# A change to a kernel

A Trainium2 kernel in Tile. Each change is traced through the code before it is run; then its result is given, and at the end why.

## The inputs

From the reference program:

~~~python
D_MODEL = 1024
BATCH = 1
SEQ = 1024
DEPTH = 2
N_A_LAYERS = DEPTH // 2
N_B_LAYERS = DEPTH - N_A_LAYERS
D_FF = 4 * D_MODEL
A_HEADS = 4
A_QK_DIM = D_MODEL // (2 * A_HEADS)
A_V_DIM = D_MODEL // A_HEADS
A_CHUNK = 64
A_Q_COLS = A_HEADS * A_QK_DIM
A_V_COLS = A_HEADS * A_V_DIM
A_IN_COLS = 2 * A_Q_COLS + 2 * A_V_COLS + 2 * A_HEADS
B_HEADS = 8
B_HEAD_DIM = D_MODEL // (2 * B_HEADS)
B_V_DIM = 2 * B_HEAD_DIM
B_Q_COLS = B_HEADS * 2 * B_HEAD_DIM
B_K_COLS = B_HEADS * 2 * B_HEAD_DIM
B_KV_COLS = B_K_COLS + B_HEADS * B_V_DIM
Q_BLOCK = 128
ROPE_THETA = 500000.0
ROPE_DIM = B_HEAD_DIM // 4
NORM_EPS = 1e-6
SUBLN_EPS = 1e-5
kernel_name = "yoco_mlstm_diffattn_hybrid"
~~~

The reference program's inputs, by name, type and shape:

~~~text
x: float32 [1, 1024, 1024]
c: float32 [1, 1024]
positions: int32 [1, 1024]
ada_w: float32 [2, 1024, 6144]
ada_b: float32 [2, 6144]
norm_mix_g: float32 [2, 1024]
norm_mlp_g: float32 [2, 1024]
mlp_w_up: float32 [2, 1024, 4096]
mlp_w_down: float32 [2, 4096, 1024]
mlstm_w_in: float32 [1, 1024, 3080]
mlstm_b_gates: float32 [1, 2, 4]
mlstm_head_g: float32 [1, 1024]
mlstm_w_out: float32 [1, 1024, 1024]
kv_norm_g: float32 [1024]
kv_ada_w: float32 [1024, 2048]
kv_ada_b: float32 [2048]
kv_w: float32 [1024, 2048]
diff_w_q: float32 [1, 1024, 1024]
diff_lambda: float32 [1, 4, 64]
diff_subln_g: float32 [1, 128]
diff_w_out: float32 [1, 1024, 1024]
final_norm_g: float32 [1024]
~~~

## The kernel

This version passes the check below. Parts that the changes do not touch are left out, as marked.

~~~python
import math
from contextlib import ExitStack
import concourse.bass as bass
import concourse.tile as tile
from concourse import mybir
from concourse._compat import with_exitstack
F32 = mybir.dt.float32
F32R = mybir.dt.float32r
I32 = mybir.dt.int32
AF = mybir.ActivationFunctionType
ALU = mybir.AluOpType
AX = mybir.AxisListType
PSUM = bass.MemoryType.PSUM
DRAM = bass.MemoryType.DRAM
P = 128
T = 1024
D = 1024
NB = D // P
HT = 512
AH, DK, DV = 4, 128, 256
VW = DV + 2
NC = T // P
BH, BD, BV = 8, 64, 128
FFG = (6, 6, 5, 5, 5, 5)
AHEAD = 1
WPRI = 300
LN_EXP = "natural_log_exp_and_others"
NG = 2 * AH
EPS = 1e-6
SUB_EPS = 1e-5
LAM_INIT = 0.8 - 0.6 * math.exp(-0.3 * (2 - 1))
BIG = 1e30
V_ADAB, V_KVB, V_NMIX, V_NMLP, V_KVN, V_FIN, V_HEAD, V_SUB, V_FREQ = 0, 96, 112, 128, 144, 152, 160, 168, 169
NVEC = 170
C_ID, C_TRI, C_LO, C_HI, C_LAST, C_ONE, C_CAUS, C_NEG = range(8)
@with_exitstack
def tile_yoco(ctx: ExitStack, tc: tile.TileContext, x, c, pos, cst, vec, bg, lp, ada,
              w_in, w_v0, w_v, w_o, w_mo, w_kv, w_vb, w_q, w_do, w_up, w_dn, out, stop=None):
    nc = tc.nc
    pe, act, dve, sp = nc.tensor, nc.scalar, nc.vector, nc.sync
    cp = ctx.enter_context(tc.tile_pool(name="cp", bufs=1))
    rawp = ctx.enter_context(tc.tile_pool(name="rawp", bufs=3))
    wp = ctx.enter_context(tc.tile_pool(name="wp", bufs=3))
    dr = ctx.enter_context(tc.tile_pool(name="dr", bufs=1, space=DRAM))
    pools = {}
    def gps():
        return pools["g"].tile([P, HT], F32, tag="g", name="gps")
    def nps():
        return pools["n"].tile([P, HT], F32, tag="n", name="nps")
    def ctile(shape, name, dt=F32):
        return cp.tile(shape, dt, tag=name, name=name)
    def f32(ap):
        return ap.bitcast(F32)
    silp = ExitStack()
    sil = silp.enter_context(tc.tile_pool(name="silp", bufs=1, side="right")).tile([P, D], F32, tag="sil", name="sil")
    sp.dma_start(out=sil, in_=c.partition_broadcast(P))
    vc = ctile([P, NVEC], "vc")
    sp.dma_start(out=vc, in_=vec)
    cs = ctile([P, 8, P], "cs")
    ident, one = cs[:, C_ID], cs[:, C_ONE]
    identr = ctile([P, P], "identr", F32R)
    negr = ctile([P, P], "negr", F32R)
    epsc = ctile([P, 1], "epsc")
    dve.memset(epsc, EPS)
    yh = ctile([P, 2, NB, HT], "yh", F32R)
    yl = ctile([P, 2, NB, HT], "yl", F32R)
    acc = [ctile([P, HT], f"acc{h}") for h in range(2)]
    mod = ctile([P, 112], "mod")
    acol = ctile([P, 5, NB], "acol")
    tdr = dr.tile([2, 8, T], F32, tag="tdr", name="tdr")
    xdr = dr.tile([P, 2, NB, HT], F32, tag="xdr", name="xdr")
    kdr = dr.tile([2, 2 * BH, BD, T], F32, tag="kdr", name="kdr")
    qdr = dr.tile([2 * BH, 2, BD, T], F32, tag="qdr", name="qdr")
    odr = dr.tile([2, 6, P, HT], F32, tag="odr", name="odr")
    vdr = dr.tile([BH, P, NC, BV], F32, tag="vdr", name="vdr")
    def silu(dst, src, tmp):
        act.activation(tmp, src, AF.Sigmoid)
        dve.tensor_tensor(out=dst, in0=src, in1=tmp, op=ALU.mult)
    stmp = rawp.tile([P, D], F32, tag="raw", name="stmp")
    silu(sil, sil, stmp)
    with ExitStack() as ph:
        rp = ph.enter_context(tc.tile_pool(name="rp", bufs=1))
        w = T // 16
        pi = rp.tile([P, w], I32, tag="pi", name="pi")
        sp.dma_start(out=pi, in_=pos.rearrange("(c t) -> c t", t=w).partition_broadcast(8))
        ang = rp.tile([P, w], F32, tag="ang", name="ang")
        cos = rp.tile([P, w], F32, tag="cos", name="cos")
        sin = rp.tile([P, w], F32, tag="sin", name="sin")
        dve.tensor_copy(out=ang, in_=pi)
        dve.tensor_scalar(out=ang, in0=ang, scalar1=vc[:, V_FREQ:V_FREQ + 1], scalar2=None, op0=ALU.mult)
        MAGIC = 12582912.0
# ... lines 92 to 109 left out
    def ada_bias(n):
        dve.tensor_tensor(out=mod[:, n - 7:n + 1], in0=mod[:, n - 7:n + 1],
                          in1=vc[:, V_ADAB + n - 7:V_ADAB + n + 1], op=ALU.add)
    def ada_tile(n):
        r = rawp.tile([P, D], F32, tag="raw", name="adar")
        sp.dma_start(out=r, in_=ada[n])
        dve.tensor_tensor_reduce(r, r, sil, 1.0, 0.0, ALU.mult, ALU.add, mod[:, n:n + 1])
    pend = [n for n in range(16, 48)] + [n for n in range(96, 112)] + [n for n in range(48, 96)]
    def bgwork(k=1):
        for _ in range(k):
            if pend:
                n = pend.pop(0)
                ada_tile(n)
                if n % 8 == 7:
                    ada_bias(n)
    def mcol(l, which, nb):
        return mod[:, l * 48 + which * 8 + nb:l * 48 + which * 8 + nb + 1]
    def scale_cols(slot, sc0, g0):
        dve.scalar_tensor_tensor(acol[:, slot, :], mod[:, sc0:sc0 + 8], 1.0, vc[:, g0:g0 + 8], ALU.add, ALU.mult)
    def split(ph, pl, src):
        act.copy(out=ph, in_=src)
        dve.tensor_tensor(out=pl, in0=src, in1=f32(ph), op=ALU.subtract)
    def wload(src, shape, nbg=1):
        with tc.high_priority(offset=WPRI):
            r = rawp.tile(shape, F32, tag="raw", name="wraw")
            sp.dma_start(out=r, in_=src)
            h = wp.tile(shape, F32R, tag="wh", name="wh")
            l = wp.tile(shape, F32R, tag="wl", name="wl")
            split(h, l, r)
        bgwork(nbg)
        return h, l
    def mm3(ps, wh, wl, a, b, first, last):
        pe.matmul(ps, lhsT=wh, rhs=a, start=first, stop=False)
        pe.matmul(ps, lhsT=wh, rhs=b, start=False, stop=False)
        pe.matmul(ps, lhsT=wl, rhs=a, start=False, stop=last)
    def gemm(srcs, nk, ah, al, consume, nbg=1, halves=(0, 1), first=2, merged=False, hooks=None, pre=None,
             after=None, joint=False):
        sizes = [first]
        while sum(sizes) < len(srcs):
            sizes.append(min(2, len(srcs) - sum(sizes)))
        groups = [list(range(sum(sizes[:i]), sum(sizes[:i + 1]))) for i in range(len(sizes))]
        def load(g):
            return [wload(srcs[i], [P, nk, P], nbg(i) if callable(nbg) else nbg) for i in g]
        nxt = pre or load(groups[0])
        for gi, g in enumerate(groups):
            ws, n = nxt, len(g)
            if hooks and gi in hooks:
                hooks[gi]()
            if merged and gi == 0:
                passes = [[(h, i) for h in halves for i in range(n)]]
            else:
                passes = [[(halves[0], i) for i in range(n)]]
                if len(halves) == 1 and gi:
                    passes = [[(halves[0], i)] for i in range(n)]
                elif len(halves) == 2:
                    if gi == 0:
                        passes += [[(halves[1], i) for i in range(min(2, n))]] + [[(halves[1], i)] for i in range(2, n)]
                    else:
                        passes += [[(halves[1], i)] for i in range(n)]
            held = {}
            for pi, cells in enumerate(passes):
                for c in cells:
                    held[c] = gps()
                for k in range(nk):
                    for h, i in cells:
                        mm3(held[h, i], ws[i][0][:, k], ws[i][1][:, k], ah(h, k), al(h, k), k == 0, k == nk - 1)
                    if k == 0 and pi == 0 and gi + 1 < len(groups):
                        nxt = load(groups[gi + 1])
                for h in halves:
                    if joint and gi == 0 and (h, 0) in held and (h, 1) not in held:
                        continue
                    idx = sorted(i for hh, i in held if hh == h)
                    if idx:
                        consume(g[idx[0]], h, [held.pop((h, i)) for i in idx])
                        if after and idx[-1] == n - 1 and (gi, h) in after:
                            after[gi, h]()
    def yhk(half, k):
        return yh[:, half, k]
    def ylk(half, k):
        return yl[:, half, k]
    def token_steps(src, w, consume, nbg=1, hook=None):
        ws = [wload(src[j], [P, 4, w], nbg) for j in range(2)]
        for tb in range(NC):
            ps = gps()[:, :w]
            half, o = tb // 4, (tb % 4) * P
            for k in range(NB):
                wh, wl = ws[k // 4]
                a, b = yh[:, half, k, o:o + P], yl[:, half, k, o:o + P]
                pe.matmul(ps, lhsT=a, rhs=wh[:, k % 4], start=k == 0, stop=False)
                pe.matmul(ps, lhsT=a, rhs=wl[:, k % 4], start=False, stop=False)
                pe.matmul(ps, lhsT=b, rhs=wh[:, k % 4], start=False, stop=k == NB - 1)
                if k % 2:
                    yield
            consume(tb, ps)
            if tb == 3 and hook:
                hook()
    def token_major(*args, **kw):
        for _ in token_steps(*args, **kw):
            pass
    def sumsq(np_, src, half, first):
        if first:
            act.activation(acc[half], src, AF.Square)
        else:
            s = np_.tile([P, HT], F32, tag="s", name="sq")
            act.activation(s, src, AF.Square)
            dve.tensor_tensor(out=acc[half], in0=acc[half], in1=s, op=ALU.add)
    def rstd_of(np_, half, ps=None):
# ... lines 217 to 219 left out
        v = np_.tile([P, HT], F32, tag="s", name="nv")
        q = np_.tile([P, HT], F32, tag="s", name="nq")
        r = np_.tile([P, HT], F32, tag=f"rb{half}", name="rb", bufs=1)
        act.activation(r, ps, AF.Ln, bias=epsc, scale=1.0 / D)
# ... lines 224 to 229 left out
    def modulate1(np_, xt, rb, half, k, a, b, on_act=False):
        z = np_.tile([P, HT], F32, tag="s", name="z")
        dve.tensor_tensor(out=z, in0=xt[:, half, k], in1=rb, op=ALU.mult)
        act.activation(yh[:, half, k], z, AF.Identity, bias=b, scale=a)
        if on_act:
            act.activation(z, z, AF.Identity, bias=b, scale=a)
        else:
            dve.tensor_scalar(out=z, in0=z, scalar1=a, scalar2=b, op0=ALU.mult, op1=ALU.add)
        dve.tensor_tensor(out=yl[:, half, k], in0=z, in1=f32(yh[:, half, k]), op=ALU.subtract)
    def modulate(np_, xt, rb, half, slot, shift):
        for k in range(NB):
            modulate1(np_, xt, rb, half, k, acol[:, slot, k:k + 1], shift(k), k % 2 == 1)
    def rstd_small(lp2, d1, n):
        r = lp2.tile([P, n], F32, tag="r", name="r")
        w2 = lp2.tile([P, n], F32, tag="w2", name="w2")
        act.activation(r, d1, AF.Ln)
        act.activation(r, r, AF.Exp, scale=-0.5)
        dve.tensor_tensor(out=w2, in0=r, in1=r, op=ALU.mult)
        dve.scalar_tensor_tensor(w2, w2, -0.5, d1, ALU.mult, ALU.mult)
        dve.scalar_tensor_tensor(r, w2, 1.5, r, ALU.add, ALU.mult)
        return r
    def load_x(xt, src):
        for half in range(2):
            for k in range(0, NB, 4):
                sp.dma_start(out=xt[:, half, k:k + 4], in_=src[:, half, k:k + 4])
    def finish(xt):
        for half in range(2):
            sp.dma_start(out=out[:, half], in_=xt[:, half])
    start = ExitStack()
    xp = start.enter_context(tc.tile_pool(name="xp", bufs=1, side="right"))
    np_ = start.enter_context(tc.tile_pool(name="np0", bufs=4, side="right"))
    pools["g"] = start.enter_context(tc.tile_pool(name="pg0", bufs=4, space=PSUM))
    pools["n"] = start.enter_context(tc.tile_pool(name="pn0", bufs=2, space=PSUM))
    xt = xp.tile([P, 2, NB, HT], F32, tag="x", name="x")
    with ExitStack() as ph:
        ap0 = ph.enter_context(tc.tile_pool(name="ap0", bufs=8))
        def ada_pair(k):
            for n in (k, 8 + k):
                r = ap0.tile([P, D], F32, tag="r", name="adar")
                sp.dma_start(out=r, in_=ada[n])
                dve.tensor_tensor_reduce(r, r, sil, 1.0, 0.0, ALU.mult, ALU.add, mod[:, n:n + 1])
            dve.tensor_tensor(out=mod[:, k:k + 9:8], in0=mod[:, k:k + 9:8],
                              in1=vc[:, V_ADAB + k:V_ADAB + k + 9:8], op=ALU.add)
            dve.scalar_tensor_tensor(acol[:, 0, k:k + 1], mod[:, 8 + k:9 + k], 1.0, vc[:, V_NMIX + k:V_NMIX + k + 1],
                                     ALU.add, ALU.mult)
        def norm0(half):
            ps = nps()
            for k in range(NB):
                q = np_.tile([P, HT], F32, tag="s", name="sq")
                act.activation(q, xt[:, half, k], AF.Square)
                pe.matmul(ps, lhsT=one, rhs=q, start=k == 0, stop=k == NB - 1)
            return rstd_of(np_, half, ps)
        for k in range(3):
            ada_pair(k)
        for k in range(0, NB, 4):
            sp.dma_start(out=xt[:, 0, k:k + 4], in_=x[:, 0, k:k + 4])
        sp.dma_start(out=cs, in_=cst)
        pre = [wload(w_in[n], [P, NB, P], 0) for n in range(2)]
        for k in range(0, NB, 4):
            sp.dma_start(out=xt[:, 1, k:k + 4], in_=x[:, 1, k:k + 4])
        act.copy(out=identr, in_=ident)
        act.copy(out=negr, in_=cs[:, C_NEG])
# ... lines 292 to 298 left out
    mp = mps.enter_context(tc.tile_pool(name="mp", bufs=1))
    qT = mp.tile([P, AH, T], F32, tag="qT", name="qT")
    kT = mp.tile([P, AH, T], F32, tag="kT", name="kT")
    gt = mp.tile([P, NC, NG], F32, tag="gt", name="gt")
    bgt = mp.tile([P, NG], F32, tag="bgt", name="bgt")
    sp.dma_start(out=bgt, in_=bg.partition_broadcast(P))
    with start:
        def qk_out(g, half, pss):
            for i, ps in enumerate(pss):
                nb = g + i
                if nb < AH:
                    act.copy(out=qT[:, nb, half * HT:half * HT + HT], in_=ps)
                else:
                    act.mul(out=kT[:, nb - AH, half * HT:half * HT + HT], in_=ps, mul=float(DK ** -0.5))
# ... lines 313 to 315 left out
    vp = vps.enter_context(tc.tile_pool(name="vp", bufs=1, side="right"))
    va = vp.tile([P, NC, AH, VW], F32, tag="va", name="va")
    dve.memset(va[:, :, :, DV:], 1.0)
    def transposed(half, psum):
        for vb in range(NB):
            ps = psum(vb)
            h, v0 = vb // 2, (vb % 2) * P
            for q in range(4):
                pe.transpose(ps[:, q * P:(q + 1) * P], va[:, half * 4 + q, h, v0:v0 + P], ident)
            g = vc[:, V_HEAD + vb:V_HEAD + vb + 1]
            act.mul(out=yh[:, half, vb], in_=ps, mul=g)
            dve.scalar_tensor_tensor(yl[:, half, vb], ps, g, f32(yh[:, half, vb]), ALU.mult, ALU.subtract)
    with ExitStack() as ph:
        pools["g"] = ph.enter_context(tc.tile_pool(name="pg1", bufs=3, space=PSUM))
        pm = ph.enter_context(tc.tile_pool(name="pm", bufs=1, space=PSUM))
        def v_out(h):
            off = NG if h == 0 else 0
            def f(tb, ps):
                act.copy(out=va[:, tb, h, 0:DV], in_=ps[:, off:])
                if h == 0:
                    dve.tensor_tensor(out=gt[:, tb], in0=ps[:, 0:NG], in1=bgt, op=ALU.add)
            return f
        token_major(w_v0, DV + NG, v_out(0))
        def small(name):
            return mp.tile([P, NC, AH], F32, tag=name, name=name)
# ... lines 341 to 353 left out
        m, fp, nb0, fe, ml, u, mm, b0, me, wsx, wold, em = [
            small(n) for n in ("m", "fp", "nb0", "fe", "ml", "u", "mm", "b0", "me", "wsx", "wold", "em")]
        def flat(t):
            return t.rearrange("p c h -> p (c h)")
        with ExitStack() as ph1:
            trp = ph1.enter_context(tc.tile_pool(name="tr", bufs=1))
            rows = trp.tile([AH, 3, T], F32, tag="rows", name="rows")
            for j, src in enumerate((ic, lf)):
                for half in range(2):
                    ps = pm.tile([P, HT], F32, tag="mb", name="rps")
# ... lines 364 to 367 left out
            ps = pm.tile([P, HT], F32, tag="mb", name="mps")
# ... lines 369 to 371 left out
        lp2 = ph.enter_context(tc.tile_pool(name="lp2", bufs=2))
        ps = pm.tile([P, HT], F32, tag="mb", name="mps")
        for j, (sel, src) in enumerate(((C_TRI, lf), (C_LO, lf), (C_HI, lf), (C_LAST, m))):
            pe.matmul(ps[:, j * 32:j * 32 + 32], lhsT=cs[:, sel], rhs=flat(src), start=True, stop=True)
        for j, dst in enumerate((fp, nb0, fe, ml)):
            dve.tensor_copy(out=flat(dst), in_=ps[:, j * 32:j * 32 + 32])
        dve.tensor_tensor(out=mm, in0=m, in1=fp, op=ALU.subtract)
# ... lines 379 to 387 left out
        def recurrence(h):
            C = None
            for half in range(2):
# ... lines 391 to 393 left out
                mb = pm.tile([P, 4, P], F32, tag="mb", name="mb")
                for q in range(4):
                    pe.transpose(mb[:, q], mm[:, half * 4 + q, h:h + 1].to_broadcast([P, P]), ident)
                wi = lp2.tile([P, 4, P], F32, tag="wi", name="wi")
                dve.tensor_tensor(out=wi, in0=mb, in1=cs[:, C_CAUS:C_CAUS + 1].to_broadcast([P, 4, P]), op=ALU.add)
                qs = lp2.tile([P, 4, P], F32, tag="qs", name="qs")
# ... lines 400 to 406 left out
                sps = pm.tile([P, 4, P], F32, tag="s", name="sps")
# ... lines 408 to 410 left out
                kps = pm.tile([P, 4, P], F32, tag="k", name="kps")
                for q in range(4):
                    pe.transpose(kps[:, q], kT[:, h, tsl[q]], ident)
                kw = lp2.tile([P, 4, P], F32, tag="kw", name="kw")
                dve.tensor_tensor(out=kw, in0=kps, in1=wsx[:, chs, h].unsqueeze(2).to_broadcast([P, 4, P]), op=ALU.mult)
                ss = lp2.tile([P, 4], F32, tag="ss", name="ss")
                for q in range(4):
                    ch = half * 4 + q
                    ps = pm.tile([P, HT], F32, tag="h", name="hps")[:, :VW]
# ... lines 420 to 422 left out
                    if ch < NC - 1:
                        Cn = lp2.tile([P, VW], F32, tag="C", name="C")
                        st = pm.tile([P, HT], F32, tag="st", name="stps")[:, :VW]
# ... lines 426 to 430 left out
                        C = Cn
                    act.copy(out=va[:, ch, h], in_=ps)
                    jk = lp2.tile([P, DV], F32, tag="jk", name="jk", bufs=1)
                    act.activation(jk, va[:, ch, h, 0:DV], AF.Square, accum_out=ss[:, q:q + 1])
                den = va[:, chs, h, DV]
                d1 = lp2.tile([P, 4], F32, tag="d1", name="d1")
# ... lines 437 to 445 left out
        def o_out(h):
            def f(tb, ps):
                s = lp2.tile([P, DV], F32, tag="os", name="os")
                sig[0] = act.activation(s, ps, AF.Sigmoid)
                dve.tensor_tensor(out=va[:, tb, h, 0:DV], in0=va[:, tb, h, 0:DV], in1=s, op=ALU.mult)
            return f
# ... lines 452 to 456 left out
        for h in range(AH):
            token_major(w_o[h], DV, o_out(h),
                        hook=(lambda: transposed(0, lambda vb: pm.tile([P, HT], F32, tag="mb" if vb % 2 else "s", name="tps")))
# ... lines 460 to 463 left out
    def residual(np_, xt, gcol, norm):
        def f(g, half, pss):
            for i, ps in enumerate(pss):
                nb = g + i
                dve.scalar_tensor_tensor(xt[:, half, nb], ps, gcol(nb), xt[:, half, nb], ALU.mult, ALU.add)
                if norm:
                    sumsq(np_, xt[:, half, nb], half, nb == 0)
        return f
    def mlp_norm(np_, l, xt, slot, half=0):
        def f():
            rb = rstd_of(np_, half)
            modulate(np_, xt, rb, half, slot, lambda k: mcol(l, 3, k))
        return f
    def mlp(np_, l, xt, slot, nbg, hook, before=None):
        mlp_norm(np_, l, xt, slot, 1)()
        with ExitStack() as ph:
            hp = ph.enter_context(tc.tile_pool(name=f"hp{l}", bufs=1))
            hh = hp.tile([P, 2, max(FFG), HT], F32R, tag="hh", name="hh")
            hl = hp.tile([P, 2, max(FFG), HT], F32R, tag="hl", name="hl")
            f0, d0 = 0, 0
            for gi, n in enumerate(FFG):
                def up_out(g, half, pss):
                    for i, ps in enumerate(pss):
                        j = g + i
                        r = np_.tile([P, HT], F32, tag="s", name="r")
                        act.activation(r, ps, AF.Relu)
                        act.activation(hh[:, half, j], r, AF.Square)
                        dve.tensor_tensor(out=r, in0=r, in1=r, op=ALU.mult)
                        dve.tensor_tensor(out=hl[:, half, j], in0=r, in1=f32(hh[:, half, j]), op=ALU.subtract)
# ... lines 493 to 506 left out
    def resident(ph, name):
        xp = ph.enter_context(tc.tile_pool(name="xp" + name, bufs=1))
        np_ = ph.enter_context(tc.tile_pool(name="np" + name, bufs=4))
        pools["g"] = ph.enter_context(tc.tile_pool(name="pg" + name, bufs=4, space=PSUM))
        pools["n"] = ph.enter_context(tc.tile_pool(name="pn" + name, bufs=3, space=PSUM))
        return xp.tile([P, 2, NB, HT], F32, tag="x", name="x"), np_
    l0 = ExitStack()
    xt, np_ = resident(l0, "1")
    def project0(half, hooks):
        gemm([w_mo[n] for n in range(8)], NB, yhk, ylk, residual(np_, xt, lambda nb: mcol(0, 2, nb), True), 0, (half,),
             hooks=hooks)
# ... lines 518 to 530 left out
    def q_norm(half):
        def f():
            kvn[half] = rstd_of(np_, half)
            modulate(np_, xt, kvn[half], half, 3, lambda k: mcol(1, 0, k))
            sp.dma_start(out=xdr[:, half], in_=xt[:, half])
        return f
# ... lines 537 to 546 left out
    scr = rps.enter_context(tc.tile_pool(name="scr", bufs=2, side="right"))
    cos = scr.tile([P, T], F32, tag="cos", name="cos", bufs=1)
    sin = scr.tile([P, T], F32, tag="sin", name="sin", bufs=1)
    for j, t in enumerate((cos, sin)):
        sp.dma_start(out=t, in_=tdr[j].partition_broadcast(16))
    def rope_out(dst, scale):
        def f(g, half, pss):
            tsl = slice(half * HT, half * HT + HT)
            def store(nb, src, sc):
                h = scr.tile([P, HT], F32R, tag="sh", name="sh")
                l = scr.tile([P, HT], F32R, tag="sl", name="sl")
                if sc != 1.0:
                    act.mul(out=h, in_=src, mul=sc)
                    dve.scalar_tensor_tensor(l, src, sc, f32(h), ALU.mult, ALU.subtract)
                else:
                    split(h, l, src)
                for s, t in ((0, h), (1, l)):
                    sp.dma_start(out=dst(s)[:, nb * 8:nb * 8 + 8, tsl], in_=f32(t))
            if g == 0:
                a, b = pss[:2]
                r1 = scr.tile([P, HT], F32, tag="r1", name="r1", bufs=1)
                r2 = scr.tile([P, HT], F32, tag="r2", name="r2", bufs=1)
                t = scr.tile([P, HT], F32, tag="t", name="t", bufs=1)
# ... lines 570 to 583 left out
    def v_store(cc, scr):
        def f(tb, ps):
            v = scr.tile([P, 2, BV], F32, tag="sv", name="sv")
            act.copy(out=v, in_=ps.rearrange("p (h v) -> p h v", h=2))
            for j in range(2):
                sp.dma_start(out=vdr[2 * cc + j, :, tb], in_=v[:, j])
        return f
# ... lines 591 to 593 left out
    def kv_norm(half):
        return lambda: modulate(np_, xt, kvn[half], half, 2, lambda k: mod[:, 96 + k:97 + k])
# ... lines 596 to 602 left out
    gsub = ctile([P, 1], "gsub")
    with ExitStack() as ph:
        lamp = ph.enter_context(tc.tile_pool(name="lamp", bufs=1))
        lpt = lamp.tile([P, 4, BD], F32, tag="lpt", name="lpt")
        sp.dma_start(out=lpt, in_=lp.partition_broadcast(P))
        lam = lamp.tile([P, 2], F32, tag="lam", name="lam")
# ... lines 609 to 615 left out
    with ExitStack() as ph:
        kp = ph.enter_context(tc.tile_pool(name="kp", bufs=2))
        ap_ = ph.enter_context(tc.tile_pool(name="ap", bufs=2))
        psc = ph.enter_context(tc.tile_pool(name="psc", bufs=2, space=PSUM))
        pt = ph.enter_context(tc.tile_pool(name="pt", bufs=3, space=PSUM))
        pools["g"] = ph.enter_context(tc.tile_pool(name="pf", bufs=1, space=PSUM))
        heads, units = {}, {}
        def load(h):
            ka, kb, qs = [], [], []
            for f in range(2):
                g = 2 * h + f
                a = kp.tile([P, T], F32R, tag=f"ka{f}", name="ka")
                b = kp.tile([P, T], F32R, tag=f"kb{f}", name="kb")
                q = kp.tile([P, T], F32R, tag=f"q{f}", name="q")
                sp.dma_start(out=f32(q), in_=qdr[g].rearrange("s d t -> (s d) t"))
                for s, t in ((0, a), (1, b)):
                    for dup in range(2):
                        sp.dma_start(out=f32(t[dup * BD:dup * BD + BD]), in_=kdr[s, g])
                ka.append(a)
                kb.append(b)
                qs.append(q)
            heads[h] = dict(ka=ka, kb=kb, qs=qs)
        def load_v(h):
            v = heads[h]["v"] = kp.tile([P, NC, BV], F32, tag="v", name="v")
            sp.dma_start(out=v, in_=vdr[h])
        def scores(h, qb):
            H = heads[h]
            n = qb + 1
            if qb % 4 == 0:
                H["ls"] = ap_.tile([P, 2, 4], F32, tag="ls", name="ls", bufs=4)
            ls, pp = H["ls"], []
            both = psc.tile([P, 2, HT], F32, tag="sc", name="sc") if n <= 4 else None
            mx = ap_.tile([P, 2], F32, tag="mx", name="mx", bufs=4)
            for f in range(2):
                ps = both[:, f] if n <= 4 else psc.tile([P, T], F32, tag="sc", name="sc")
                lq = H["qs"][f][:, qb * P:qb * P + P]
                for k0 in range(0, n * P, HT):
                    k1 = min(n * P, k0 + HT)
                    last = k1 == n * P
                    pe.matmul(ps[:, k0:k1], lhsT=lq, rhs=H["ka"][f][:, k0:k1], start=True, stop=False)
                    pe.matmul(ps[:, k0:k1], lhsT=lq, rhs=H["kb"][f][:, k0:k1], start=False, stop=not last)
                pe.matmul(ps[:, n * P - P:n * P], lhsT=identr, rhs=negr, start=False, stop=True)
                if n > 4:
                    dve.tensor_reduce(out=mx[:, f:f + 1], in_=ps[:, 0:n * P], axis=AX.X, op=ALU.max, negate=True)
                elif f == 1:
                    dve.tensor_reduce(out=mx, in_=both[:, :, 0:n * P], axis=AX.X, op=ALU.max, negate=True)
                pp.append(ps)
            pf = [ap_.tile([P, T], F32, tag=f"p{f}", name="pf", bufs=AHEAD + 1) for f in range(2)]
            for f in range(2):
                act.activation(pf[f][:, 0:n * P], pp[f][:, 0:n * P], AF.Exp, bias=mx[:, f:f + 1],
                               accum_out=ls[:, f, qb % 4:qb % 4 + 1])
            units[h, qb] = pf, ls
        def combine(h, qb):
            H = heads[h]
            n, j = qb + 1, qb % 4
            (p0, p1), ls = units.pop((h, qb))
            cc = ap_.tile([P, 1], F32, tag="cc", name="cc", bufs=4)
            dve.reciprocal(cc, ls[:, 1, j:j + 1])
            dve.scalar_tensor_tensor(cc, ls[:, 0, j:j + 1], nlam, cc, ALU.mult, ALU.mult)
            dve.scalar_tensor_tensor(p0[:, 0:n * P], p1[:, 0:n * P], cc, p0[:, 0:n * P], ALU.mult, ALU.add)
            at = ap_.tile([P, NC, P], F32, tag="at", name="at")
            for k0 in range(0, n, 4):
                k1 = min(n, k0 + 4)
                ps = pt.tile([P, 4, P], F32, tag="tp", name="tps")
                for k in range(k0, k1):
                    pe.transpose(ps[:, k - k0], p0[:, k * P:k * P + P], ident)
                act.copy(out=at[:, k0:k1], in_=ps[:, 0:k1 - k0])
            units[h, qb] = at, ls
        def values(h, qb):
            H = heads[h]
            n, j = qb + 1, qb % 4
            at, ls = units.pop((h, qb))
            if j == 0:
                H["o"] = ap_.tile([P, 4, BV], F32, tag="o32", name="o32")
                H["ss"] = ap_.tile([P, 4], F32, tag="ss", name="ss", bufs=3)
            ps = pt.tile([P, HT], F32, tag="tp", name="ops")[:, 0:BV]
            for k in range(n):
                pe.matmul(ps, lhsT=at[:, k], rhs=H["v"][:, k], start=k == 0, stop=k == n - 1)
            act.copy(out=H["o"][:, j], in_=ps)
            sq = ap_.tile([P, BV], F32, tag="sq", name="sq")
            act.activation(sq, H["o"][:, j], AF.Square, accum_out=H["ss"][:, j:j + 1])
            return H["o"], H["ss"], ls
        def subnorm(h, half, o32, ss, ls):
            v = ap_.tile([P, 4], F32, tag="v", name="v")
            dve.scalar_tensor_tensor(v, ls[:, 0], SUB_EPS, ls[:, 0], ALU.mult, ALU.mult)
            dve.scalar_tensor_tensor(v, ss, 1.0 / BV, v, ALU.mult, ALU.add)
            r = rstd_small(ap_, v, 4)
            dve.tensor_tensor(out=o32, in0=o32, in1=r.unsqueeze(2).to_broadcast([P, 4, BV]), op=ALU.mult)
            ps = pt.tile([P, HT], F32, tag="tp", name="rps")
            for qb in range(4):
                pe.transpose(ps[:, qb * P:qb * P + P], o32[:, qb], ident)
            if h < 6:
                ot = ap_.tile([P, HT], F32, tag="ot", name="ot")
                act.mul(out=ot, in_=ps, mul=gsub)
                sp.dma_start(out=odr[half, h], in_=ot)
            else:
                act.mul(out=yh[:, half, h], in_=ps, mul=gsub)
                dve.scalar_tensor_tensor(yl[:, half, h], ps, gsub, f32(yh[:, half, h]), ALU.mult, ALU.subtract)
        def reload(half, h):
            ot = ap_.tile([P, HT], F32, tag="ot", name="ot")
            sp.dma_start(out=ot, in_=odr[half, h])
            split(yh[:, half, h], yl[:, half, h], ot)
        def chunks():
            for cc in range(1, 4):
                yield from token_steps(w_vb[cc], 256, v_store(cc, ap_))
        seq = [(h, qb) for h in range(BH) for qb in range(NC)]
        load(0)
        load_v(0)
        for i in range(AHEAD):
            scores(*seq[i])
        norms = []
        filler, done = chunks(), 0
        back = [(half, h) for half in range(2) for h in range(6)]
        for i in range(len(seq) + 2):
            if i < 45:
                goal = 32 * (i + 1) // 13 if i < 13 else 32 + 2 * (i - 12)
                while done < min(goal, 96):
                    next(filler, None)
                    done += 1
            elif i == 45:
                for _ in filler:
                    pass
            if i % 8 == 6 and i < 56:
                load_v(i // 8 + 1)
            if i >= 50 and back:
                reload(*back.pop(0))
            if i < len(seq):
                h, qb = seq[i]
                if qb == 1 and h + 1 < BH:
                    load(h + 1)
                if i + AHEAD < len(seq):
                    scores(*seq[i + AHEAD])
                combine(h, qb)
            while norms:
                subnorm(*norms.pop(0))
            if 0 < i <= len(seq):
                h, qb = seq[i - 1]
                r = values(h, qb)
                if qb % 4 == 3:
                    norms.append((h, qb // 4) + r)
    with ExitStack() as ph:
        xt, np_ = resident(ph, "2")
        load_x(xt, xdr)
        scale_cols(4, 48 + 32, V_NMLP + 8)
        def project1(half, hooks):
            gemm([w_do[n] for n in range(8)], NB, yhk, ylk, residual(np_, xt, lambda nb: mcol(1, 2, nb), True), 0,
                 (half,), hooks=hooks)
        project1(0, None)
# ... lines 764 to 767 left out
        def final(half):
            rb = rstd_of(np_, half)
            for k in range(NB):
                dve.scalar_tensor_tensor(xt[:, half, k], xt[:, half, k], vc[:, V_FIN + k:V_FIN + k + 1], rb,
                                         ALU.mult, ALU.mult)
                sp.dma_start(out=out[:, half, k], in_=xt[:, half, k])
# ... lines 774 to 780 left out
    def cont(v):
        return np.ascontiguousarray(v)
    def station(w):
        n = w.shape[1] // P
        return cont(w.reshape(NB, P, n, P).transpose(2, 1, 0, 3))
    def moving(w, cols):
        n = w.shape[1] // cols
        return cont(w.reshape(2, 4, P, n, cols).transpose(3, 0, 2, 1, 4))
    def col(v):
        return v.reshape(-1, P).T
# ... lines 791 to 795 left out
    cst = np.zeros((P, 8, P), f)
# ... lines 797 to 821 left out
    def rotated(w):
        return w.reshape(D, 2 * BH, 8, 8).transpose(0, 2, 1, 3).reshape(D, D)
# ... lines 824 to 839 left out
_INS = ["x", "c", "pos", "cst", "vec", "bg", "lp", "ada", "w_in", "w_v0", "w_v", "w_o", "w_mo", "w_kv", "w_vb",
        "w_q", "w_do", "w_up", "w_dn"]
_OUT = (P, 2, NB, HT)
def kernel(**inputs):
# ... lines 844 to 849 left out
    for name in _INS:
        v = np.ascontiguousarray(laid[name])
        arrays[f"in_{name}_dram"] = v
        args.append(nc.dram_tensor(f"in_{name}_dram", v.shape, mybir.dt.from_np(v.dtype), kind="ExternalInput").ap())
    args.append(nc.dram_tensor("out_0_dram", _OUT, F32, kind="ExternalOutput").ap())
# ... lines 855 to 860 left out
~~~

## The check

Each version is built for the chip and then run in the instruction-level simulator with its race detector on. The run must end, and the outputs must be finite and agree with the reference within bounds. A version can fail by a data race, a semaphore race, a deadlock, NaN or inf, wrong values, a read of memory that it has not written, or a refusal by the build. The simulator fills memory that was never written with NaN and refuses most reads of bytes that still belong to an earlier tile. Tile gives a tile its slot at its first write; tiles of one tag take their slots in the order in which the code first writes them, while other ready work may be reordered; a deadlock over slots is found when the kernel is built. The race detector takes semaphore waits and drains, with what follows from them, as order. Queue order serves between TensorE's matmuls and transposes, except in the row-tile case below; on another engine it does not order a compute instruction's write after an earlier compute instruction's read, whatever the distance. It also counts as data races, when nothing orders them, two engines on one PSUM bank and 32-partition quadrant, reads included; two matmuls from different row tiles of one tiling mode into one bank and quadrant; and two Pool instructions in which different Q7 cores both read or both write the same 16 partitions, the cores being counted from each operand's start partition. A wait on an engine's compute instruction covers its earlier compute instructions. Most reads of SBUF or PSUM bytes last written under another tensor's name are refused, padding included.

## Change 1, to the kernel above

~~~diff
--- before.py
+++ after.py
@@ -1,5 +1,5 @@
 import math
-from contextlib import ExitStack
+from contextlib import ExitStack, nullcontext
 import concourse.bass as bass
 import concourse.tile as tile
 from concourse import mybir
@@ -22,7 +22,11 @@
 NC = T // P
 BH, BD, BV = 8, 64, 128
 FFG = (6, 6, 5, 5, 5, 5)
-AHEAD = 1
+AHEAD = 2
+OTB = 2
+STEPS = "scnv"
+FULL, PSTEP = 4, 4
+ORDER = {(0, 8): (0, 1, 2, 3, 4, 5, 6, 7), (0, 4): (0, 1, 2, 3), (4, 8): (4, 5, 6, 7)}
 WPRI = 300
 LN_EXP = "natural_log_exp_and_others"
 NG = 2 * AH
@@ -32,7 +36,8 @@
 BIG = 1e30
 V_ADAB, V_KVB, V_NMIX, V_NMLP, V_KVN, V_FIN, V_HEAD, V_SUB, V_FREQ = 0, 96, 112, 128, 144, 152, 160, 168, 169
 NVEC = 170
-C_ID, C_TRI, C_LO, C_HI, C_LAST, C_ONE, C_CAUS, C_NEG = range(8)
+C_ID, C_ONE, C_NEG, C_TRI, C_LO, C_HI, C_LAST, C_CAUS = range(8)
+CK = 3
 @with_exitstack
 def tile_yoco(ctx: ExitStack, tc: tile.TileContext, x, c, pos, cst, vec, bg, lp, ada,
               w_in, w_v0, w_v, w_o, w_mo, w_kv, w_vb, w_q, w_do, w_up, w_dn, out, stop=None):
@@ -56,7 +61,7 @@
     sp.dma_start(out=sil, in_=c.partition_broadcast(P))
     vc = ctile([P, NVEC], "vc")
     sp.dma_start(out=vc, in_=vec)
-    cs = ctile([P, 8, P], "cs")
+    cs = ctile([P, CK, P], "cs")
     ident, one = cs[:, C_ID], cs[:, C_ONE]
     identr = ctile([P, P], "identr", F32R)
     negr = ctile([P, P], "negr", F32R)
@@ -71,7 +76,7 @@
     xdr = dr.tile([P, 2, NB, HT], F32, tag="xdr", name="xdr")
     kdr = dr.tile([2, 2 * BH, BD, T], F32, tag="kdr", name="kdr")
     qdr = dr.tile([2 * BH, 2, BD, T], F32, tag="qdr", name="qdr")
-    odr = dr.tile([2, 6, P, HT], F32, tag="odr", name="odr")
+    odr = dr.tile([2, BH, 2, P, HT], F32, tag="odr", name="odr")
     vdr = dr.tile([BH, P, NC, BV], F32, tag="vdr", name="vdr")
     def silu(dst, src, tmp):
         act.activation(tmp, src, AF.Sigmoid)
@@ -187,7 +192,7 @@
         return yh[:, half, k]
     def ylk(half, k):
         return yl[:, half, k]
-    def token_steps(src, w, consume, nbg=1, hook=None):
+    def token_steps(src, w, consume, nbg=1, hook=None, gate=nullcontext):
         ws = [wload(src[j], [P, 4, w], nbg) for j in range(2)]
         for tb in range(NC):
             ps = gps()[:, :w]
@@ -195,9 +200,10 @@
             for k in range(NB):
                 wh, wl = ws[k // 4]
                 a, b = yh[:, half, k, o:o + P], yl[:, half, k, o:o + P]
-                pe.matmul(ps, lhsT=a, rhs=wh[:, k % 4], start=k == 0, stop=False)
-                pe.matmul(ps, lhsT=a, rhs=wl[:, k % 4], start=False, stop=False)
-                pe.matmul(ps, lhsT=b, rhs=wh[:, k % 4], start=False, stop=k == NB - 1)
+                with gate():
+                    pe.matmul(ps, lhsT=a, rhs=wh[:, k % 4], start=k == 0, stop=False)
+                    pe.matmul(ps, lhsT=a, rhs=wl[:, k % 4], start=False, stop=False)
+                    pe.matmul(ps, lhsT=b, rhs=wh[:, k % 4], start=False, stop=k == NB - 1)
                 if k % 2:
                     yield
             consume(tb, ps)
@@ -283,7 +289,7 @@
             ada_pair(k)
         for k in range(0, NB, 4):
             sp.dma_start(out=xt[:, 0, k:k + 4], in_=x[:, 0, k:k + 4])
-        sp.dma_start(out=cs, in_=cst)
+        sp.dma_start(out=cs, in_=cst[:, 0:CK])
         pre = [wload(w_in[n], [P, NB, P], 0) for n in range(2)]
         for k in range(0, NB, 4):
             sp.dma_start(out=xt[:, 1, k:k + 4], in_=x[:, 1, k:k + 4])
@@ -302,6 +308,8 @@
     gt = mp.tile([P, NC, NG], F32, tag="gt", name="gt")
     bgt = mp.tile([P, NG], F32, tag="bgt", name="bgt")
     sp.dma_start(out=bgt, in_=bg.partition_broadcast(P))
+    cm = mp.tile([P, 8 - CK, P], F32, tag="cm", name="cm")
+    sp.dma_start(out=cm, in_=cst[:, CK:])
     with start:
         def qk_out(g, half, pss):
             for i, ps in enumerate(pss):
@@ -372,7 +380,7 @@
         lp2 = ph.enter_context(tc.tile_pool(name="lp2", bufs=2))
         ps = pm.tile([P, HT], F32, tag="mb", name="mps")
         for j, (sel, src) in enumerate(((C_TRI, lf), (C_LO, lf), (C_HI, lf), (C_LAST, m))):
-            pe.matmul(ps[:, j * 32:j * 32 + 32], lhsT=cs[:, sel], rhs=flat(src), start=True, stop=True)
+            pe.matmul(ps[:, j * 32:j * 32 + 32], lhsT=cm[:, sel - CK], rhs=flat(src), start=True, stop=True)
         for j, dst in enumerate((fp, nb0, fe, ml)):
             dve.tensor_copy(out=flat(dst), in_=ps[:, j * 32:j * 32 + 32])
         dve.tensor_tensor(out=mm, in0=m, in1=fp, op=ALU.subtract)
@@ -395,7 +403,7 @@
                 for q in range(4):
                     pe.transpose(mb[:, q], mm[:, half * 4 + q, h:h + 1].to_broadcast([P, P]), ident)
                 wi = lp2.tile([P, 4, P], F32, tag="wi", name="wi")
-                dve.tensor_tensor(out=wi, in0=mb, in1=cs[:, C_CAUS:C_CAUS + 1].to_broadcast([P, 4, P]), op=ALU.add)
+                dve.tensor_tensor(out=wi, in0=mb, in1=cm[:, C_CAUS - CK:C_CAUS - CK + 1].to_broadcast([P, 4, P]), op=ALU.add)
                 qs = lp2.tile([P, 4, P], F32, tag="qs", name="qs")
                 for q in range(4):
                     ch = half * 4 + q
@@ -617,33 +625,34 @@
         kp = ph.enter_context(tc.tile_pool(name="kp", bufs=2))
         ap_ = ph.enter_context(tc.tile_pool(name="ap", bufs=2))
         psc = ph.enter_context(tc.tile_pool(name="psc", bufs=2, space=PSUM))
-        pt = ph.enter_context(tc.tile_pool(name="pt", bufs=3, space=PSUM))
-        pools["g"] = ph.enter_context(tc.tile_pool(name="pf", bufs=1, space=PSUM))
-        heads, units = {}, {}
-        def load(h):
+        pt = ph.enter_context(tc.tile_pool(name="pt", bufs=2, space=PSUM))
+        pools["g"] = ph.enter_context(tc.tile_pool(name="pf", bufs=2, space=PSUM))
+        heads, units, lead = {}, {}, [None]
+        def load(h, b0, b1):
             ka, kb, qs = [], [], []
+            qt, kt = slice(b0 * P, b1 * P), slice(0, b1 * P)
             for f in range(2):
                 g = 2 * h + f
                 a = kp.tile([P, T], F32R, tag=f"ka{f}", name="ka")
                 b = kp.tile([P, T], F32R, tag=f"kb{f}", name="kb")
                 q = kp.tile([P, T], F32R, tag=f"q{f}", name="q")
-                sp.dma_start(out=f32(q), in_=qdr[g].rearrange("s d t -> (s d) t"))
+                sp.dma_start(out=f32(q[:, qt]), in_=qdr[g, :, :, qt].rearrange("s d t -> (s d) t"))
                 for s, t in ((0, a), (1, b)):
                     for dup in range(2):
-                        sp.dma_start(out=f32(t[dup * BD:dup * BD + BD]), in_=kdr[s, g])
+                        sp.dma_start(out=f32(t[dup * BD:dup * BD + BD, kt]), in_=kdr[s, g, :, kt])
                 ka.append(a)
                 kb.append(b)
                 qs.append(q)
             heads[h] = dict(ka=ka, kb=kb, qs=qs)
-        def load_v(h):
-            v = heads[h]["v"] = kp.tile([P, NC, BV], F32, tag="v", name="v")
-            sp.dma_start(out=v, in_=vdr[h])
+        def load_v(h, b0, b1):
+            heads[h]["v"] = kp.tile([P, NC, BV], F32, tag="v", name="v")
+            sp.dma_start(out=heads[h]["v"][:, 0:b1], in_=vdr[h, :, 0:b1])
         def scores(h, qb):
             H = heads[h]
             n = qb + 1
-            if qb % 4 == 0:
-                H["ls"] = ap_.tile([P, 2, 4], F32, tag="ls", name="ls", bufs=4)
-            ls, pp = H["ls"], []
+            if ("ls", qb // 4) not in H:
+                H["ls", qb // 4] = ap_.tile([P, 2, 4], F32, tag="ls", name="ls", bufs=6)
+            ls, pp = H["ls", qb // 4], []
             both = psc.tile([P, 2, HT], F32, tag="sc", name="sc") if n <= 4 else None
             mx = ap_.tile([P, 2], F32, tag="mx", name="mx", bufs=4)
             for f in range(2):
@@ -652,7 +661,7 @@
                 for k0 in range(0, n * P, HT):
                     k1 = min(n * P, k0 + HT)
                     last = k1 == n * P
-                    pe.matmul(ps[:, k0:k1], lhsT=lq, rhs=H["ka"][f][:, k0:k1], start=True, stop=False)
+                    lead[0] = pe.matmul(ps[:, k0:k1], lhsT=lq, rhs=H["ka"][f][:, k0:k1], start=True, stop=False)
                     pe.matmul(ps[:, k0:k1], lhsT=lq, rhs=H["kb"][f][:, k0:k1], start=False, stop=not last)
                 pe.matmul(ps[:, n * P - P:n * P], lhsT=identr, rhs=negr, start=False, stop=True)
                 if n > 4:
@@ -660,7 +669,7 @@
                 elif f == 1:
                     dve.tensor_reduce(out=mx, in_=both[:, :, 0:n * P], axis=AX.X, op=ALU.max, negate=True)
                 pp.append(ps)
-            pf = [ap_.tile([P, T], F32, tag=f"p{f}", name="pf", bufs=AHEAD + 1) for f in range(2)]
+            pf = [ap_.tile([P, T], F32, tag=f"p{f}", name="pf", bufs=AHEAD + 1 - f * (AHEAD - 1)) for f in range(2)]
             for f in range(2):
                 act.activation(pf[f][:, 0:n * P], pp[f][:, 0:n * P], AF.Exp, bias=mx[:, f:f + 1],
                                accum_out=ls[:, f, qb % 4:qb % 4 + 1])
@@ -685,17 +694,19 @@
             H = heads[h]
             n, j = qb + 1, qb % 4
             at, ls = units.pop((h, qb))
-            if j == 0:
-                H["o"] = ap_.tile([P, 4, BV], F32, tag="o32", name="o32")
-                H["ss"] = ap_.tile([P, 4], F32, tag="ss", name="ss", bufs=3)
-            ps = pt.tile([P, HT], F32, tag="tp", name="ops")[:, 0:BV]
+            if ("o", qb // 4) not in H:
+                H["o", qb // 4] = ap_.tile([P, 4, BV], F32, tag="o32", name="o32", bufs=3), ap_.tile(
+                    [P, 4], F32, tag="ss", name="ss", bufs=4), []
+            o32, ss, seen = H["o", qb // 4]
+            ps = gps()[:, 0:BV]
             for k in range(n):
                 pe.matmul(ps, lhsT=at[:, k], rhs=H["v"][:, k], start=k == 0, stop=k == n - 1)
-            act.copy(out=H["o"][:, j], in_=ps)
+            act.copy(out=o32[:, j], in_=ps)
             sq = ap_.tile([P, BV], F32, tag="sq", name="sq")
-            act.activation(sq, H["o"][:, j], AF.Square, accum_out=H["ss"][:, j:j + 1])
-            return H["o"], H["ss"], ls
-        def subnorm(h, half, o32, ss, ls):
+            act.activation(sq, o32[:, j], AF.Square, accum_out=ss[:, j:j + 1])
+            seen.append(qb)
+            return (o32, ss, ls) if len(seen) == 4 else None
+        def subnorm(direct, h, half, o32, ss, ls):
             v = ap_.tile([P, 4], F32, tag="v", name="v")
             dve.scalar_tensor_tensor(v, ls[:, 0], SUB_EPS, ls[:, 0], ALU.mult, ALU.mult)
             dve.scalar_tensor_tensor(v, ss, 1.0 / BV, v, ALU.mult, ALU.add)
@@ -704,55 +715,109 @@
             ps = pt.tile([P, HT], F32, tag="tp", name="rps")
             for qb in range(4):
                 pe.transpose(ps[:, qb * P:qb * P + P], o32[:, qb], ident)
-            if h < 6:
-                ot = ap_.tile([P, HT], F32, tag="ot", name="ot")
-                act.mul(out=ot, in_=ps, mul=gsub)
-                sp.dma_start(out=odr[half, h], in_=ot)
-            else:
+            if direct:
                 act.mul(out=yh[:, half, h], in_=ps, mul=gsub)
                 dve.scalar_tensor_tensor(yl[:, half, h], ps, gsub, f32(yh[:, half, h]), ALU.mult, ALU.subtract)
+                return
+            oh = ap_.tile([P, HT], F32R, tag="ot", name="oh", bufs=OTB)
+            ol = ap_.tile([P, HT], F32R, tag="ot", name="ol", bufs=OTB)
+            act.mul(out=oh, in_=ps, mul=gsub)
+            dve.scalar_tensor_tensor(ol, ps, gsub, f32(oh), ALU.mult, ALU.subtract)
+            for j, t in enumerate((oh, ol)):
+                sp.dma_start(out=odr[half, h, j], in_=f32(t))
         def reload(half, h):
-            ot = ap_.tile([P, HT], F32, tag="ot", name="ot")
-            sp.dma_start(out=ot, in_=odr[half, h])
-            split(yh[:, half, h], yl[:, half, h], ot)
+            for j, t in enumerate((yh, yl)):
+                sp.dma_start(out=f32(t[:, half, h]), in_=odr[half, h, j])
         def chunks():
             for cc in range(1, 4):
                 yield from token_steps(w_vb[cc], 256, v_store(cc, ap_))
-        seq = [(h, qb) for h in range(BH) for qb in range(NC)]
-        load(0)
-        load_v(0)
+        def project_a():
+            nxt = wload(w_do[0], [P, NB, P], 0)
+            for nb in range(NB):
+                wh, wl = nxt
+                xs = ap_.tile([P, HT], F32, tag="ot", name="xs", bufs=OTB)
+                sp.dma_start(out=xs, in_=xdr[:, 0, nb])
+                ps = gps()
+                for k in range(NB):
+                    mm3(ps, wh[:, k], wl[:, k], yhk(0, k), ylk(0, k), k == 0, k == NB - 1)
+                    if k == 0 and nb + 1 < NB:
+                        nxt = wload(w_do[nb + 1], [P, NB, P], 0)
+                    yield
+                dve.scalar_tensor_tensor(xs, ps, mcol(1, 2, nb), xs, ALU.mult, ALU.add)
+                sp.dma_start(out=xdr[:, 0, nb], in_=xs)
+                if nb == 0:
+                    act.activation(acc[0], xs, AF.Square)
+                else:
+                    s = ap_.tile([P, HT], F32, tag="ot", name="xq", bufs=OTB)
+                    act.activation(s, xs, AF.Square)
+                    dve.tensor_tensor(out=acc[0], in0=acc[0], in1=s, op=ALU.add)
+        jobs = [(h, 0, NC) for h in range(FULL)]
+        jobs += [(h, q0, q0 + 4) for q0 in (0, 4) for h in range(FULL, BH)]
+        seq = [(h, qb) for h, q0, q1 in jobs for qb in ORDER[q0, q1]]
+        load_at, v_at, due, n = {}, {}, [(0, 0)], 0
+        for j, (h, q0, q1) in enumerate(jobs[1:]):
+            ln = jobs[j][2] - jobs[j][1]
+            load_at[n + 1] = (h, q0, q1)
+            v_at[n + ln - 2] = (h, q0, q1)
+            if h >= 2 and due[-1][1] < (h // 2 - 1) * 32 + q1 * 4:
+                due.append((n + ln - 2, (h // 2 - 1) * 32 + q1 * 4))
+            n += ln
+        def goal(i):
+            for (i0, g0), (i1, g1) in zip(due, due[1:]):
+                if i0 <= i <= i1:
+                    return g0 + (g1 - g0) * (i - i0) // (i1 - i0)
+            return due[-1][1]
+        load(*jobs[0])
+        load_v(*jobs[0])
         for i in range(AHEAD):
             scores(*seq[i])
-        norms = []
-        filler, done = chunks(), 0
-        back = [(half, h) for half in range(2) for h in range(6)]
+        norms, back, begun = [], ([], []), []
+        fill, proj, done = chunks(), project_a(), 0
+        ready = (80, 96)
         for i in range(len(seq) + 2):
-            if i < 45:
-                goal = 32 * (i + 1) // 13 if i < 13 else 32 + 2 * (i - 12)
-                while done < min(goal, 96):
-                    next(filler, None)
-                    done += 1
-            elif i == 45:
-                for _ in filler:
-                    pass
-            if i % 8 == 6 and i < 56:
-                load_v(i // 8 + 1)
-            if i >= 50 and back:
-                reload(*back.pop(0))
-            if i < len(seq):
-                h, qb = seq[i]
-                if qb == 1 and h + 1 < BH:
-                    load(h + 1)
+            while done < goal(i):
+                next(fill, None)
+                done += 1
+                if done == ready[1]:
+                    for _ in fill:
+                        pass
+            if i in v_at:
+                load_v(*v_at[i])
+            for half in range(2):
+                if back[half] and done >= ready[half]:
+                    reload(*back[half].pop(0))
+            if i in load_at:
+                load(*load_at[i])
+            def do_scores():
                 if i + AHEAD < len(seq):
                     scores(*seq[i + AHEAD])
-                combine(h, qb)
-            while norms:
-                subnorm(*norms.pop(0))
-            if 0 < i <= len(seq):
-                h, qb = seq[i - 1]
-                r = values(h, qb)
-                if qb % 4 == 3:
-                    norms.append((h, qb // 4) + r)
+            def do_combine():
+                if i < len(seq):
+                    combine(*seq[i])
+            def do_norms():
+                while norms:
+                    nrm = norms.pop(0)
+                    direct = done >= ready[nrm[1]]
+                    subnorm(direct, *nrm)
+                    if not direct:
+                        back[nrm[1]].append((nrm[1], nrm[0]))
+                    if nrm[0] == BH - 1 and nrm[1] == 0:
+                        begun.append(i)
+            def do_values():
+                if 0 < i <= len(seq):
+                    h, qb = seq[i - 1]
+                    r = values(h, qb)
+                    if r:
+                        norms.append((h, qb // 4) + r)
+            for step in STEPS:
+                dict(s=do_scores, c=do_combine, n=do_norms, v=do_values)[step]()
+            if begun and i > begun[0] and not back[0]:
+                for _ in range(PSTEP):
+                    next(proj, None)
+        while back[1]:
+            reload(*back[1].pop(0))
+        for _ in proj:
+            pass
     with ExitStack() as ph:
         xt, np_ = resident(ph, "2")
         load_x(xt, xdr)
@@ -760,7 +825,6 @@
         def project1(half, hooks):
             gemm([w_do[n] for n in range(8)], NB, yhk, ylk, residual(np_, xt, lambda nb: mcol(1, 2, nb), True), 0,
                  (half,), hooks=hooks)
-        project1(0, None)
         project1(1, {1: mlp_norm(np_, 1, xt, 4)} if stop != 3 else None)
         if stop == 3:
             finish(xt)
~~~

### Trace

1. The hunks, in order.
 - Import of `nullcontext`; `AHEAD` 1→2; `OTB`, `STEPS`, `FULL`, `PSTEP` and `ORDER` are new.
 - Constants are renumbered, `cs` shrinks to `[P, 3, P]`, and the other five planes go to a tile `cm` in `mp`.
 - `odr` becomes `[2, BH, 2, P, HT]`.
 - `token_steps` gets `gate`, default `nullcontext`.
 - Attention pools: `pt` 3→2 and `pf` 1→2.
 - `load` and `load_v` take block ranges; `ls` has 6 slots, `p1` 2, `o32` 3, `ss` 4.
 - `values` moves to `gps()`. `subnorm` writes `yh/yl` directly or spills a split pair to `odr`; `reload` reads it back.
 - `project_a` does layer 1's half 0 projection inside attention, and `project1(0, None)` goes.
 - The main loop is driven by `jobs`, `load_at`, `v_at` and `due`.

2. Constants. Is each plane written before it is read? `cs` is loaded from `cst[:, 0:CK]` and holds ID, ONE, NEG. `cm` is loaded from `cst[:, CK:]`, planes 3 to 7, read as `cm[:, sel - CK]`, indices 0 to 4. The host lines filling `cst` are left out; if they use the `C_` names they follow the renumbering. The readers of `cm` shown lie in the recurrence phase, after its DMA. Nothing fails in what is printed.

3. PSUM. `psc` holds 2 slots of `[P, 2, HT]` fp32, 4 KiB each, which is 4 banks. `pt` takes 2 and `pf` 2. The sum is 8 banks, which the Trainium skill's PSUM page gives as the whole of a partition. It fits.

4. `gps()` with two slots. A filler tile stays open over four `next` calls while `values` takes the other slot and frees it at `act.copy(out=o32[:, j], in_=ps)`. The filler's matmuls do not depend on `values`, so this forms no cycle.

5. `p1` with two slots at `AHEAD = 2`. At i=0 `scores` writes the third `p1` before `combine(0)`, in code order, frees the first. Can it lock? The first is freed by `dve.scalar_tensor_tensor(p0..., p1..., cc, ...)`, which needs `ls[:, 1, 0]` and `ls[:, 0, 0]`. The pending Exp writes `ls[:, 1, 2]`, other bytes. With dependencies taken by bytes, `combine(0)` is ready while that Exp waits for its slot. Whether the build tracks these columns apart is not printed; this remains a small doubt.

6. The jobs. `jobs` is (0..3, 0, 8), then (4..7, 0, 4), then (4..7, 4, 8); 4·8+4·4+4·4 = 64 units. Starts are 0, 8, 16, 24, 32, 36, 40, 44, 48, 52, 56, 60. A `load` falls at start+1 of the preceding job and the first `scores` of the new job at end−2; for length 4 that is n+1 against n+2. `load` replaces `heads[h]`, and `load_v` adds "v" later. For head 4 the replacement is at i=45, and its first half's last `values` was at i=36. Those lookups close.

7. `due`, by hand. It starts at (0,0). For h=2, n=8 and ln=8: (14, 32). h=3: 32 is not above 32. h=4, n=24: (30, 48). h=6, n=36 and ln=4: (38, 80). The second-half jobs of heads 4 and 5 ask 64, below 80. Head 6's second half, n=52: (54, 96). `v_at[6]` is head 1, `v_at[14]` is (2, 0, 8), `v_at[30]` is (4, 0, 4).

8. What do 32 `next` calls complete? In `token_steps` the lines are `if k % 2: yield` inside the k loop, then `consume(tb, ps)` after it. Call 1 ends at tb=0, k=1; call 4 ends at tb=0, k=7, still before `consume(0, ps)`. Call 5 runs `consume(0)`. So call 4m stops before `consume(m−1)`. Call 32 stops at tb=7, k=7, with all matmuls of chunk 1 emitted but `consume(7)` not entered. `consume` is `v_store`, which alone issues `sp.dma_start(out=vdr[2 * cc + j, :, tb], in_=v[:, j])`.

9. Trip i=14. `goal(14)` matches its first pair, 0 ≤ 14 ≤ 14, and gives 0 + 32·14//14 = 32. `while done < goal(i)` leaves done at 32. Next comes `if i in v_at: load_v(*v_at[i])`, that is `load_v(2, 0, 8)`: `in_=vdr[h, :, 0:b1]` reads `vdr[2, :, 0:8]`. Chunk cc=1 is the writer of heads 2 and 3, and its tb=7 store is emitted only by call 33. `goal(15)` = 32 + 16·1//16 = 33, so that call comes at i=15, one trip late.

10. Does anything else fill `vdr[2, :, 7]`? `chunks` covers cc 1 to 3; chunk 0's `v_store`, whatever calls it, names heads 0 and 1. The before version drew further: its goal at i=14 was 32+2·2 = 36, so `consume(7)` had been emitted at call 33. There the surplus steps covered the deferred consume; the new `due` table asks for the exact count.

11. Can the reorder rescue it? Tile orders accesses by the code's order: the read is recorded first, so the later store is made to wait for it. The load therefore gets 128 values per partition, for block 7 of head 2, from bytes that nothing wrote. `values(2, 7)` multiplies them at k=7, so it is consumed.

12. The same count elsewhere. At i=30 done is 48 and `load_v(4, 0, 4)` wants chunk 2's tb=3, whose consume is call 49: missing again. At i=38 done is 80 and `load_v(6, 0, 4)` lacks tb=3 of chunk 3, call 81. At 96 the line `if done == ready[1]: for _ in fill: pass` drains the generator, so i=54 is sound.

13. `yh` reuse. At done=80 the half 0 matmuls of chunk 3 (tb 0 to 3) are emitted, so a direct write or reload of `yh[:, 0]` follows its readers in code. The drain at 96 does the same for half 1. `odr` pairs are written in `subnorm` before `reload`. In `project_a`, `xdr[:, 0]` is read, updated and later read by `load_x`; `acc[0]` is built for the half's norm. None of these shows a fault earlier in the code than step 9.

14. Weighing. The read of `vdr[2, :, 7]` ahead of its store is fixed by code order and occurs on every schedule; the `p1` doubt of step 5 is only possible. The forecast is a failure by a read of DRAM scratch not yet written; since such bytes are NaN in the simulator, it may instead be reported as NaN.

Verdict before the run: it reads memory that it has not written, or goes out of bounds (chance of passing: 4 in 100).

### Result

The version deadlocked.

~~~text
DeadlockException: Deadlock detected!
Tile ol_13580 (needed by I-13582, InstTensorScalarPtr from kernel.py::725) is waiting for a slot of tag 'ot' of pool 'ap' (bufs=2); all of that tag's slots are held by oh_13579, xs_13486.
Tile gps_13900 (needed by I-13901, InstMatmult from kernel.py::703) is waiting for a slot of tag 'g' of pool 'pf' (bufs=2); all of that tag's slots are held by gps_13675, gps_13809.
Tile wh_14241 (needed by I-14243, InstTensorCopy from kernel.py::135) is waiting for a slot of tag 'wh' (without tag= or offset=, a tile's tag is its name) of pool 'wp' (bufs=3); all of that tag's slots are held by wh_13815, wh_13984, wh_14114.
Tile wraw_14404 (needed by I-14405, InstDMACopy from kernel.py::140) is waiting for a slot of tag 'raw' of pool 'rawp' (bufs=3); all of that tag's slots are held by wraw_14239, wraw_14384, wraw_14390.
Tile tps_13956 (needed by I-13957, InstMatmult from kernel.py::690) is waiting for a slot of tag 'tp' of pool 'pt' (bufs=2); all of that tag's slots are held by rps_13574, tps_13950.
Tile at_13949 (needed by I-13955, InstTensorCopy from kernel.py::691) is waiting for a slot of tag 'at' (without tag= or offset=, a tile's tag is its name) of pool 'ap' (bufs=2); all of that tag's slots are held by at_13780, at_13869.
Tile pf_14012 (needed by I-14014, InstActivation from kernel.py::674) is waiting for a slot of tag 'p0' of pool 'ap' (bufs=3); all of that tag's slots are held by pf_13772, pf_13861, pf_13941.
Tile sc_14064 (needed by I-14065, InstMatmult from kernel.py::664) is waiting for a slot of tag 'sc' (without tag= or offset=, a tile's tag is its name) of pool 'psc' (bufs=2); all of that tag's slots are held by sc_13998, sc_14057.
If the tiles on a line above must be live at the same time, raise bufs= for their tag or give some of them another tag.
  line 919, in kernel: with tile.TileContext(nc, schedule_with_timeline_sim=True) as tc:
~~~

## Trying a fix

Tag `ot` has two slots, held by `xs_13486` and `oh_13579`. `project_a` takes `xs` before its matmul loop and yields with it open; at i=53 done is 95, so `subnorm` for head 4, half 1 spills and needs `oh` and `ol` together. `ol_13580` waits for a slot, but for nb > 0 `xs` is freed only after the Square into `xq`, whose slot comes after `ol` in code order. The `g`, `wh`, `raw`, `tp`, `at`, `p0` and `sc` lines follow from this. Taking `xs` after the loop leaves no yield between `xs` and `xq` and needs no space. A repair must also cure steps 8 to 12 of the trace, hidden behind the build: `due` needs one more call for the deferred consume at i=14, 30 and 38.

~~~diff
--- before.py
+++ after.py
@@ -736,6 +736,4 @@
             for nb in range(NB):
                 wh, wl = nxt
-                xs = ap_.tile([P, HT], F32, tag="ot", name="xs", bufs=OTB)
-                sp.dma_start(out=xs, in_=xdr[:, 0, nb])
                 ps = gps()
                 for k in range(NB):
@@ -744,4 +742,6 @@
                         nxt = wload(w_do[nb + 1], [P, NB, P], 0)
                     yield
+                xs = ap_.tile([P, HT], F32, tag="ot", name="xs", bufs=OTB)
+                sp.dma_start(out=xs, in_=xdr[:, 0, nb])
                 dve.scalar_tensor_tensor(xs, ps, mcol(1, 2, nb), xs, ALU.mult, ALU.add)
                 sp.dma_start(out=xdr[:, 0, nb], in_=xs)
@@ -760,6 +760,6 @@
             load_at[n + 1] = (h, q0, q1)
             v_at[n + ln - 2] = (h, q0, q1)
-            if h >= 2 and due[-1][1] < (h // 2 - 1) * 32 + q1 * 4:
-                due.append((n + ln - 2, (h // 2 - 1) * 32 + q1 * 4))
+            if h >= 2 and due[-1][1] < (h // 2 - 1) * 32 + q1 * 4 + 1:
+                due.append((n + ln - 2, (h // 2 - 1) * 32 + q1 * 4 + 1))
             n += ln
         def goal(i):
~~~

No `ot` tile now stays open over a yield, so `oh` and `ol` always find two slots. The goals become 33, 49, 81 and 97, so each needed `v_store` precedes its `load_v`; the drain still fires at 96, now at i=53, before that trip's direct write of `yh`. No pool grows. The filler and the projection can still hold both `g` slots while `values` waits, but neither needs `values` to finish. A fault in later code that the deadlock hid is the main risk. Chance of passing: 85 in 100.

The patched version passed the check.

The patched version passed, so the `ot` cycle is gone and no read of unwritten `vdr` bytes remains; it was not run on a chip. The patch cures the fault and keeps the change. It gives up loading `xs` ahead of the matmuls in code order. No run tested a hunk alone: the new `due` counts also turn the spill at i=53 into a direct write, so the run does not tell which of the two hunks removed the cycle.

## Why change 1 failed

By the check, tiles of one tag are first written in code order, so when all slots of a tag are held, one of the holders must be freeable without the tile that waits or a later one of that tag. Here `oh` is freed only once `ol` is written, and `xs` only once `xq` is, which comes after `ol`. Before the change, `ot` tiles lived within one call of `subnorm` or `reload`, and the projection ran after attention with `xt` from its own pool. For `vdr`, a load sees only stores emitted earlier in the code; the old goals had steps to spare.

On a chip. The build stops while the instructions are being ordered, so no program exists and nothing reaches a chip.

The trace in hindsight. Step 13 passed over `project_a` with the order of `xdr` and `acc[0]` and never counted tag `ot`; step 4 examined a suspended generator only for `gps()`, and there only the filler, not `project_a`. Listing the holders of `tag="ot"` across `yield`, with `goal(53)` = 95, shows `xs`, `oh`, `ol`, `xq` before any run.

Step 14 ranked first a fault that could appear only once a program runs, while the build stops earlier. The arithmetic of steps 8 to 12 recounts correctly: call 32 does stop before `consume(7)`, and `load_v(2, 0, 8)` precedes that store. No run shows its outcome, since the failing version was never simulated. The patched version does not have it: its goal at i=14 is 33, the call that emits the store.

Step 5's doubt about `p1` is not in the message, and the patched version passed with `AHEAD` and that slot count unchanged.

To carry over. When a generator that holds a tile across `yield` shares a tag with code run between its steps, write out that tag's first writes in code order and check, wherever a tile finds all slots held, that at least one holder can be freed without that tile or a later one in that order.
